# A change to a kernel

A Trainium2 kernel in Tile. Each change is traced through the code before it is run; then its result is given, and at the end why.

## The inputs

From the reference program:

~~~python
D_MODEL = 1024
BATCH = 1
SEQ = 1024
DEPTH = 2
PLE_DIM = 256
N_EVEN = (DEPTH + 1) // 2
N_ODD = DEPTH // 2
SSD_HEADS = 16
SSD_HEAD_DIM = 64
SSD_INNER = SSD_HEADS * SSD_HEAD_DIM
SSD_GROUPS = 2
SSD_HPG = SSD_HEADS // SSD_GROUPS
SSD_STATE = 128
SSD_CONV = 4
SSD_CHUNK = 128
SSD_XBC = SSD_INNER + 2 * SSD_GROUPS * SSD_STATE
SC_DIM = 1024
SC_CONV = 3
MIX_IN = SSD_INNER + SSD_XBC + SSD_HEADS + 3 * SC_DIM
MIX_OUT = SSD_INNER + SC_DIM
ATTN_HEADS = 16
ATTN_KV_HEADS = 4
ATTN_GROUP = ATTN_HEADS // ATTN_KV_HEADS
ATTN_HEAD_DIM = 64
WINDOW = 128
ATTN_BLOCK = 128
QKV_DIM = (ATTN_HEADS + 2 * ATTN_KV_HEADS) * ATTN_HEAD_DIM
D_FF = ((8 * D_MODEL + 3 * 256 - 1) // (3 * 256)) * 256
ALPHA = (2 * DEPTH) ** 0.25
BETA = (8 * DEPTH) ** -0.25
LN_EPS = 1e-5
RMS_EPS = 1e-5
kernel_name = 'hybrid_ssd_shortconv_swa_deepnorm'
~~~

The reference program's inputs, by name, type and shape:

~~~text
x: float32 [1, 1024, 1024]
p: float32 [2, 1, 1024, 256]
w_in_mix: float32 [1, 1024, 5648]
ssd_conv_w: float32 [1, 4, 1536]
ssd_conv_b: float32 [1, 1536]
ssd_dt_bias: float32 [1, 16]
ssd_a_log: float32 [1, 16]
ssd_d: float32 [1, 16]
ssd_norm_w: float32 [1, 1024]
sc_conv_w: float32 [1, 3, 1024]
w_out_mix: float32 [1, 2048, 1024]
w_qkv: float32 [1, 1024, 1536]
b_qkv: float32 [1, 1536]
attn_sinks: float32 [1, 16]
w_o: float32 [1, 1024, 1024]
b_o: float32 [1, 1024]
ln_mix_g: float32 [2, 1024]
ln_mix_b: float32 [2, 1024]
w_ffn_gate: float32 [2, 1024, 2816]
w_ffn_up: float32 [2, 1024, 2816]
w_ffn_down: float32 [2, 2816, 1024]
ln_ffn_g: float32 [2, 1024]
ln_ffn_b: float32 [2, 1024]
w_ple: float32 [2, 256, 1024]
w_ple_gate: float32 [2, 1024, 1024]
b_ple_gate: float32 [2, 1024]
~~~

## The kernel

This version passes the check below. Parts that the changes do not touch are left out, as marked.

~~~python
from contextlib import ExitStack
import concourse.bass as bass
import concourse.tile as tile
from concourse import mybir
from concourse._compat import with_exitstack
F32 = mybir.dt.float32
F32R = mybir.dt.float32r
AF = mybir.ActivationFunctionType
ALU = mybir.AluOpType
AX = mybir.AxisListType
PSUM = bass.MemoryType.PSUM
P = 128
NT = 1024
HB = 512
KT = 8
MT = 8
LAG = 4
PLAG = 6
NFF = 22
NCH = 8
ALPHA = 4.0 ** 0.25
EPS = 1e-5
NEG = -1.0e30
_VEC = [("conv_w", 48), ("conv_b", 12), ("ssd_d", 8), ("norm_w", 8), ("sc_w", 24), ("b_q", 8), ("b_k", 2), ("b_o", 8),
        ("ln_mix_g", 16), ("ln_mix_b", 16), ("ln_ffn_g", 16), ("ln_ffn_b", 16), ("b_ple", 16)]
VC = {}
# ... lines 27 to 30 left out
NVEC = _n
RC = {"dt_bias": 0, "a_log": 16, "sinks": 32, "b_v": 48}
NROW = 48 + 256
@with_exitstack
def trunk(ctx: ExitStack, tc: tile.TileContext, xT, pT, w_in, w_dt, w_out, w_q, w_k, w_v, w_o, w_gate, w_up, w_down,
          w_pg, w_p, vecs, rows, consts, sel, out, dbg=None):
    nc = tc.nc
    V = nc.vector
    G = nc.gpsimd
    A = nc.scalar
    T = nc.tensor
    cpool = ctx.enter_context(tc.tile_pool(name="cpool", bufs=1))
    xpool = ctx.enter_context(tc.tile_pool(name="xpool", bufs=16))
    wpool = ctx.enter_context(tc.tile_pool(name="wpool", bufs=3))
    spool = ctx.enter_context(tc.tile_pool(name="spool", bufs=2))
    room = {}
    def open_rooms(*names):
        for n in names:
            c = ExitStack()
            kw = {"space": PSUM} if n.startswith("ps") else {"side": "right"}
            room[n] = c, c.enter_context(tc.tile_pool(name="room_" + n, bufs=8 if n == "r" else 1, reuse_waits="tile", **kw))
    def close_rooms(*names):
        for n in names:
            room.pop(n)[0].close()
    def pool(stack, name, bufs=1, side=None):
        return stack.enter_context(tc.tile_pool(name=name, bufs=bufs, side=side, reuse_waits="tile"))
    def bank(tag, name):
        if "ps8" in room:
            return room["ps8"][1].tile([P, HB], F32, tag="ps", name=name, bufs=8)
        return room["ps"][1].tile([P, HB], F32, tag=tag, name=name, bufs={"g": 2, "c": 1, "a": 3, "b": 2}[tag])
    gtags, gcount = ["g", "g", "c"], [0]
    cst = cpool.tile([P, 640], F32, name="cst")
    ident, tri, mask, ones = cst[:, 0:128], cst[:, 128:256], cst[:, 256:512], cst[:, 512:640]
    vec = cpool.tile([P, NVEC], F32, name="vec")
    row = cpool.tile([P, NROW], F32, name="row")
    mean = cpool.tile([P, P], F32, name="mean")
    mean_r = cpool.tile([P, P], F32R, name="mean_r")
    eps = cpool.tile([P, 1], F32, name="eps")
    V.memset(eps, EPS)
    cen = row[:, 0:32]
    def vcol(name, i):
        c = VC[name] + i
        return vec[:, c:c + 1]
    def hs(H):
        return slice(H * HB, (H + 1) * HB)
    def f4(pool, name, tag="f"):
        return (pool or room["r"][1]).tile([P, NT], F32, tag=tag, name=name)
    open_rooms("r", "ps")
    def x4(name, pool=None, tag="x"):
        return (pool or xpool).tile([P, 2, HB], F32R, tag=tag, name=name)
    def gps(name="g"):
        gcount[0] += 1
        return bank(gtags[gcount[0] % len(gtags)], name)
    def split(X, src, lo_eng=None):
        A.copy(X[:, 0, :], src)
        (lo_eng or V).tensor_sub(X[:, 1, :], src, X[:, 0, :].bitcast(F32))
    count = [0]
    wpools = [wpool]
    lo_eng = [V, G]
    def unit(ap, parts=1, at=None):
        k = count[0]
        count[0] += 1
        with tc.high_priority() if k >= 5 else ExitStack():
            st = spool.tile([P, KT, P], F32, tag="st", name="st")
            if at is None:
                wpools.append(wpools.pop(0))
            W = (at or wpools[-1]).tile([P, 2, KT, P], F32R, tag="w", name="W")
            for i in range(parts):
                ks = slice(i * KT // parts, (i + 1) * KT // parts)
                nc.sync.dma_start(st[:, ks], ap[:, ks])
                A.copy(W[:, 0, ks], st[:, ks])
                lo_eng[k % len(lo_eng)].tensor_sub(W[:, 1, ks], st[:, ks], W[:, 0, ks].bitcast(F32))
        return W
    def mm3(ps, W, i, X, first, last):
        T.matmul(ps, W[:, 0, i, :], X[:, 0, :], start=first, stop=False)
        T.matmul(ps, W[:, 0, i, :], X[:, 1, :], start=False, stop=False)
        T.matmul(ps, W[:, 1, i, :], X[:, 0, :], start=False, stop=last)
    def col(W, X, H, ps=None):
        ps = ps or gps()
        for i in range(KT):
            mm3(ps, W, i, X[i][H], i == 0, i == KT - 1)
        return ps
    def stt(out, in0, scalar, in1, op0, op1, eng=None):
        return (eng or V).scalar_tensor_tensor(out=out, in0=in0, scalar=scalar, in1=in1, op0=op0, op1=op1)
    def lag_order(n, lag):
        seq = []
        for i in range(n + lag):
            if i < n:
                seq.append((i, 0))
            if i >= lag:
                seq.append((i - lag, 1))
        return seq
    def dump(name, aps):
        if dbg is not None and name in dbg:
            for i, a in enumerate(aps):
                nc.sync.dma_start(dbg[name][i], a)
    class Norm:
        def __init__(self, pool, r, dst, g, b, base, X, new=None, centered=False):
            self.new, self.centered = new, centered
            self.pool, self.r, self.dst, self.g, self.b, self.base, self.X = pool, r, dst, g, b, base, X
            self.s, self.piv, self.q = {}, {}, {}
        def square(self, H, m):
            rm = self.r[m][:, hs(H)]
            if m == 0:
                self.q[H] = self.pool.tile([P, HB], F32, tag="lnq", name="lnq", bufs=2)
                A.activation(self.q[H], rm, AF.Square)
            else:
                sq = self.pool.tile([P, HB], F32, tag="lnt", name="lnt", bufs=2)
                A.activation(sq, rm, AF.Square)
                V.tensor_add(self.q[H], self.q[H], sq)
        def add(self, H, m):
            r, h = self.r, hs(H)
            if self.centered:
                return self.square(H, m)
            if m == 0:
                self.s[H] = self.pool.tile([P, HB], F32, tag="lns", name="lns", bufs=2)
            elif m == 1:
                V.tensor_add(self.s[H], r[0][:, h], r[1][:, h])
            elif m <= 3:
                V.tensor_add(self.s[H], self.s[H], r[m][:, h])
            if m == 3:
                sr = self.pool.tile([P, HB], F32R, tag="lnt", name="lnr", bufs=2)
                A.copy(sr, self.s[H])
                pp = bank("b", "lnp")
                T.matmul(pp, mean_r, sr, start=True, stop=True)
                self.piv[H] = pp
                stt(self.s[H], pp, -4.0, self.s[H], ALU.mult, ALU.add)
                for j in range(4):
                    V.tensor_sub(r[j][:, h], r[j][:, h], pp)
                    self.square(H, j)
            elif m > 3:
                V.tensor_sub(r[m][:, h], r[m][:, h], self.piv[H])
                self.square(H, m)
                V.tensor_add(self.s[H], self.s[H], r[m][:, h])
        def finish(self, H):
            r, h, X, dst = self.r, hs(H), self.X, self.dst
            rs = bank("a", "lnw")
            if self.centered:
                T.matmul(rs, mean, self.q[H], start=True, stop=True)
                sd = self.q[H]
                A.activation(sd, rs, AF.Sqrt, bias=eps)
                V.reciprocal(out=rs, in_=sd)
                return self.scale(H, rs)
            dl = bank("a", "lnd")
            T.matmul(dl, mean, self.s[H], start=True, stop=True)
            T.matmul(rs, mean, self.q[H], start=True, stop=True)
            d2 = self.pool.tile([P, HB], F32, tag="lnt", name="lnt", bufs=2)
            A.activation(d2, dl, AF.Square)
            sd = self.q[H]
            V.tensor_tensor(out=sd, in0=rs, in1=d2, op=ALU.subtract)
            A.activation(sd, sd, AF.Sqrt, bias=eps)
            for j in range(KT):
                V.tensor_sub(r[j][:, h], r[j][:, h], dl)
                if j == 3:
                    V.reciprocal(out=rs, in_=sd)
            self.scale(H, rs)
        def scale(self, H, rs):
            r, h, X, dst = self.r, hs(H), self.X, self.dst
            for j in range(KT):
                if dst[j] is None:
                    dst[j] = f4(None, f"r{j}")
                stt(r[j][:, h], r[j][:, h], vcol(self.g, self.base + j), rs, ALU.mult, ALU.mult)
                A.activation(dst[j][:, h], r[j][:, h], AF.Identity, bias=vcol(self.b, self.base + j))
                X[j][H] = self.new(j, H) if self.new else x4(f"x{j}{H}")
                split(X[j][H], dst[j][:, h], G if j % 2 == 0 else V)
    B11, B21, B22, T1, T3, T4, T2 = range(7)
    NPAIR = NFF // 2 - 1
    def ffn_half(w, H, X, sg, hC, means=None):
        wg, wu, f = w
        if means is None:
            pg = col(wg, X, H)
        else:
            pg, pm = gps(), bank("b", "xm")
            for i in range(KT):
                mm3(pg, wg, i, X[i][H], i == 0, i == KT - 1)
                for l in range(2):
                    T.matmul(pm, mean_r, X[i][H][:, l, :], start=i == l == 0, stop=i == KT - 1 and l == 1)
            xm, xmd = means
            A.activation(xm, pm, AF.Copy, scale=0.5)
            nc.gpsimd.dma_start(xmd[H], xm)
        with tc.high_priority():
            A.activation(sg, pg, AF.Silu)
        pu = col(wu, X, H)
        with tc.high_priority():
            V.tensor_tensor(out=sg, in0=sg, in1=pu, op=ALU.mult)
            nc.sync.dma_start(hC[H, f], sg)
    def ffn_first(layer, X, tp, norm, extra):
        hC = tc.dram_tile([2, 2, P, HB], F32, name=f"hC{layer}")
        xmd = tc.dram_tile([2, P, HB], F32, name=f"xm{layer}")
        wpools[:] = [wpool]
        w = [(unit(w_gate[layer, 0]), unit(w_up[layer, 0]), 0),
             (unit(w_gate[layer, 1]), unit(w_up[layer, 1], at=extra[0]), 1)]
        for i in range(2):
            ffn_half(w[i], 0, X, tp.tile([P, HB], F32, tag="sg", name="sg"), hC,
                     (tp.tile([P, HB], F32, tag="sg", name="xm"), xmd) if i == 0 else None)
            if i == 0:
                norm.finish(1)
        return w, hC, xmd, extra
    def ffn(layer, first, X, r, X2):
        w01, hC, xmd, (wq, cq) = first
        hT = tc.dram_tile([7, NPAIR, P, HB], F32, name=f"hT{layer}")
        xs = tc.dram_tile([KT, P, NT], F32, name=f"xs{layer}")
        c1 = ExitStack()
        f1 = pool(c1, "f1")
        ta = pool(c1, "ta", bufs=3)
        tb = pool(c1, "tb", bufs=4)
        def two(pl, name, tag="T"):
            return pl.tile([P, 2, 2, HB], F32R, tag=tag, name=name)
        def f2(name):
            return f1.tile([P, HB], F32, tag="s1", name=name, bufs=3)
        for w in w01:
            ffn_half(w, 1, X, f2("sg"), hC, (f2("xm"), xmd) if w is w01[0] else None)
        def centres(f):
            t = wq.tile([P, 2, KT, P], F32, tag="w", name="dc")
            nc.gpsimd.dma_start(t, w_down[layer, f:f + 2].rearrange("f p k c -> p f k c"))
            yield
            for i in range(2):
                A.activation(t[:, i], t[:, i], AF.Identity, scale=-1.0 / 1024.0, accum_out=cen[:, f + i:f + i + 1])
            if f:
                V.tensor_add(cen[:, NFF + f // 2 - 1:NFF + f // 2], cen[:, f:f + 1], cen[:, f + 1:f + 2])
        Ta, Tb = [], []
        for k in range(4):
            a, b = r[k], r[4 + k]
            nc.sync.dma_start(xs[k], a)
            nc.sync.dma_start(xs[4 + k], b)
        for k in range(4):
            a, b = r[k], r[4 + k]
            h0, h1 = slice(0, HB), slice(HB, NT)
            V.tensor_sub(a[:, h0], a[:, h1], a[:, h0])
            V.tensor_sub(a[:, h1], b[:, h1], a[:, h1])
            V.tensor_sub(b[:, h1], b[:, h1], a[:, h0])
            V.tensor_sub(b[:, h0], b[:, h0], b[:, h1])
            for src, pl, to, eng in ((b, tb, Tb, V), (a, ta, Ta, G)):
                if pl is ta and k == 3:
                    t = [x4(f"T{k}{i}") for i in range(2)]
                    for i in range(2):
                        split(t[i], src[:, hs(i)], eng)
                    to.append(t)
                    continue
                t = two(pl, f"T{k}")
                sv = src.rearrange("p (b n) -> p b n", b=2)
                A.copy(t[:, :, 0, :], sv)
                eng.tensor_sub(t[:, :, 1, :], sv, t[:, :, 0, :].bitcast(F32))
                to.append((t[:, 0], t[:, 1]))
        Bv = {B11: [X[k][0] for k in range(4)], B21: [X[4 + k][0] for k in range(4)], B22: [X[4 + k][1] for k in range(4)],
              T1: [t[0] for t in Ta], T3: [t[1] for t in Ta], T4: [t[0] for t in Tb], T2: [t[1] for t in Tb]}
        def cast_sub(W, src, eng=None):
            A.copy(W[:, 0], src)
            (eng or V).tensor_sub(W[:, 1], src, W[:, 0].bitcast(F32))
        def weights(ap0, ap1):
            with tc.high_priority():
                a = spool.tile([P, KT, P], F32, tag="st", name="st")
                nc.sync.dma_start(a, ap0)
                b = spool.tile([P, KT, P], F32, tag="st", name="st")
                nc.sync.dma_start(b, ap1)
                def w8(name):
                    return wpool.tile([P, 2, KT, P], F32R, tag="w", name=name)
                lo, hi = slice(0, 4), slice(4, 8)
                wA = w8("wA")
                cast_sub(wA, a)
                s1 = f2("s1").rearrange("p (k m) -> p k m", m=P)
                V.tensor_add(s1, b[:, lo], b[:, hi])
                V.tensor_sub(b[:, lo], a[:, lo], b[:, lo])
                V.tensor_sub(a[:, lo], s1, a[:, lo])
                V.tensor_sub(a[:, hi], a[:, hi], a[:, lo])
                wS = w8("wS")
                cast_sub(wS, a)
                wU = x4("wU", f1, "hc").rearrange("p l (k m) -> p l k m", m=P)
                cast_sub(wU, s1)
                wV = w8("wV")
                cast_sub(wV, b)
            return {B11: (wA, 0), B21: (wA, 4), T2: (wS, 0), B22: (wS, 4), T1: (wU, 0), T3: (wV, 0), T4: (wV, 4)}
        def prod(ps, Ws, which, first):
            W, o = Ws[which]
            for k in range(4):
                x = Bv[which][k]
                for j, (l, xl) in enumerate(((0, 0), (0, 1), (1, 0))):
                    T.matmul(ps, W[:, l, o + k, :], x[:, xl, :], start=first and k == 0 and j == 0, stop=k == 3 and j == 2,
                             skip_group_check=True)
        def seven(Ws, kind):
            c1_, c2_ = f4(None, "c1"), f4(None, "c2")
            h0, h1 = slice(0, HB), slice(HB, NT)
            def hp(f, *a, **k):
                with tc.high_priority():
                    f(*a, **k)
            x, y, z = bank("a", "px"), bank("a", "py"), bank("a", "pz")
            prod(x, Ws, B11, True)
            hp(A.copy, c1_[:, h0], x)
            prod(y, Ws, B21, True)
            hp(V.tensor_add, c1_[:, h0], c1_[:, h0], y)
            prod(x, Ws, T2, False)
            hp(A.copy, c1_[:, h1], x)
            prod(z, Ws, T1, True)
            hp(A.copy, c2_[:, h1], z)
            prod(x, Ws, T3, False)
            hp(V.tensor_add, c2_[:, h1], c2_[:, h1], x)
            if kind == "swap":
                prod(x, Ws, T4, False)
                prod(z, Ws, B22, False)
            else:
                prod(z, Ws, B22, False)
            hp(V.tensor_add, c1_[:, h1], c1_[:, h1], z)
            if kind != "swap":
                prod(x, Ws, T4, False)
            return c1_, c2_, x
        def load_t(src):
            t = f4(xpool, "tf", "x").rearrange("p (b n) -> p b n", b=2)
            nc.gpsimd.dma_start(t, src.rearrange("b p n -> p b n"))
            return t
        cs = centres(0)
        for q in range(NPAIR):
            f = 2 * q + 2
            h0, h1 = slice(0, HB), slice(HB, NT)
            cs = centres(f) if q else cs
            next(cs)
            g1, g2, px = seven(weights(w_gate[layer, f], w_gate[layer, f + 1]), "")
            with tc.high_priority():
                A.activation(g1, g1, AF.Silu)
                A.activation(g2[:, h1], g2[:, h1], AF.Silu)
                A.activation(g2[:, h0], px, AF.Silu)
            next(cs, None)
            if q == 0:
                cs = centres(f)
                next(cs)
            u1, u2, px = seven(weights(w_up[layer, f], w_up[layer, f + 1]), "")
            if q == NPAIR - 1:
                early = [[load_t(hT[w, i:i + 2]) for i in (0, 2)] for w in (B11, B21)]
            with tc.high_priority():
                V.tensor_tensor(out=u2[:, h0], in0=g2[:, h0], in1=px, op=ALU.mult)
            next(cs, None)
            V.tensor_tensor(out=u2[:, h1], in0=u2[:, h1], in1=g2[:, h1], op=ALU.mult)
            V.tensor_tensor(out=u1, in0=u1, in1=g1, op=ALU.mult)
            def keep(t, at, n=2):
                nc.sync.dma_start(hT[at:at + n, q].rearrange("b p n -> p b n"), t.rearrange("p (b n) -> p b n", n=HB))
            keep(u2, B21)
            keep(u1[:, h0], B11, 1)
            n1, n2 = f4(xpool, "n1", "x"), f4(xpool, "n2", "x")
            V.tensor_sub(n1[:, h0], u1[:, h1], u1[:, h0])
            V.tensor_sub(n1[:, h1], u2[:, h1], u1[:, h1])
            V.tensor_sub(n2[:, h1], u2[:, h1], n1[:, h0])
            V.tensor_sub(n2[:, h0], u2[:, h0], n2[:, h1])
            keep(n1, T1)
            keep(n2, T4)
        c1.close()
        cq.close()
        close_rooms("r")
        c2 = ExitStack()
        fe = pool(c2, "fe")
        wraw = pool(c2, "wraw", bufs=4)
        ft = pool(c2, "ft")
        lnp = pool(c2, "lnp", side="right")
        chunks = [(0, 4), (4, 4), (8, 2)]
        rr = [f4(ft if m == KT - 1 else xpool, f"rr{m}", "rl" if m == KT - 1 else "x") for m in range(KT)]
        def residuals(ms, rx, xm):
            for m in ms:
                t = rx.pop(0)
                V.tensor_sub(t, t, xm)
                stt(rr[m], t, ALPHA, rr[m], ALU.mult, ALU.add)
        turn = [0]
        def t8(name):
            i = turn[0] % 6
            turn[0] += 1
            return (fe if i < 2 else ft).tile([P, 2, 2, HB], F32R, tag="t", name=name, bufs=2 if i < 2 else 4)
        def split_t(st):
            t = t8("tt")
            with tc.high_priority():
                A.copy(t[:, :, 0], st)
                V.tensor_sub(t[:, :, 1], st, t[:, :, 0].bitcast(F32))
            return t
        x8 = {}
        def new(j, H):
            if j % 2 == 0:
                x8[H] = wraw.tile([P, 2, 2, HB], F32R, tag="wr", name=f"x{j}{H}") if H == 1 and j >= 4 else t8(f"x{j}{H}")
            return x8[H][:, j % 2]
        norm = Norm(lnp, rr, rr, "ln_ffn_g", "ln_ffn_b", 8 * layer, X2, new, True)
        touched = set()
        def add(m, H, ps):
            o = rr[m][:, hs(H)]
            with tc.high_priority():
                if (m, H) in touched:
                    V.tensor_tensor(out=o, in0=o, in1=ps, op=ALU.add)
                else:
                    A.copy(o, ps)
            touched.add((m, H))
        for ch, (q0, n) in enumerate(chunks):
            kps = range(n // 2)
            def w8(src, name, kp, which):
                W = wpool.tile([P, 2, KT, P], F32R, tag="w", name=name)
                w = W.rearrange("p l (k m) c -> p l k m c", k=2)
                if len(src.shape) == 3:
                    src = src.rearrange("p (k m) c -> p k m c", k=2)
                if which in (T3, B22):
                    A.copy(w[:, 0], src)
                    V.tensor_sub(w[:, 1], src, w[:, 0].bitcast(F32))
                    return W
                for i in range(2):
                    f = 2 * (q0 + 2 * kp + i) + 2
                    c = NFF + f // 2 - 1 if which == T1 else f if which == B11 else f + 1
                    c = cen[:, c:c + 1]
                    A.activation(w[:, 0, i], src[:, i], AF.Identity, bias=c)
                    stt(w[:, 1, i], src[:, i], c, w[:, 0, i].bitcast(F32), ALU.add, ALU.subtract)
                return W
            def direct(kp, j):
                with tc.high_priority():
                    st = spool.tile([P, KT, P], F32, tag="st", name="st")
                    for i in range(2):
                        src = w_down[layer, 2 * (q0 + 2 * kp + i) + 2 + j].rearrange("p (m e) c -> p m e c", e=2)[:, :, 0, :]
                        nc.sync.dma_start(st[:, 4 * i:4 * i + 4], src)
                    return w8(st, "wd", kp, (B11, B21)[j])
            raws, s1s = [], []
            def raw_load():
                with tc.high_priority() if ch else ExitStack():
                    v = {}
                    for j in (0, 1) if ch else (1, 0):
                        for kp in kps:
                            t = wraw.tile([P, 2, KT, P], F32, tag="wr", name="wr")
                            for i in range(2):
                                (nc.sync if ch else nc.gpsimd).dma_start(t[:, i], w_down[layer, 2 * (q0 + 2 * kp + i) + 2 + j])
                            v[kp, j] = t.rearrange("p k (m e) c -> p k m e c", e=2)
                    raws.extend([(v[kp, 0], v[kp, 1]) for kp in kps])
            def left(kp, which):
                a, b = raws[kp]
                a11, a21, a12, a22 = a[:, :, :, 0, :], a[:, :, :, 1, :], b[:, :, :, 0, :], b[:, :, :, 1, :]
                if which == T2:
                    s1s.append(xpool.tile([P, 2, 4, P], F32, tag="x", name="s1"))
                    V.tensor_add(s1s[kp], a21, a22)
                    V.tensor_sub(a21, a11, a21)
                    V.tensor_sub(a11, s1s[kp], a11)
                    return a11
                if which == B22:
                    V.tensor_sub(a12, a12, a11)
                return {T1: s1s[kp], T3: a21, B22: a12, T4: a22}[which]
            xb, yb = [bank("a", f"dx{p}") for p in range(4)], None
            raw_load()
            rx = []
            for step, which in enumerate((B11, B21, T2, T1, T3, B22, T4)):
                into_x = step % 2 == 0
                if step in (1, 3):
                    yb = [bank("a", f"dy{p}") for p in range(4)]
                bs = xb if into_x else yb
                fresh = step in (0, 1, 3)
                for kp in kps:
                    if step == 0 or step == 1 and ch:
                        W = direct(kp, step)
                    elif step == 1:
                        with tc.high_priority():
                            W = w8(raws[kp][step][:, :, :, 0, :], "wd", kp, which)
                    else:
                        with tc.high_priority():
                            W = w8(left(kp, which), "wd", kp, which)
                    q = q0 + 2 * kp
                    tt = split_t(early[step][kp] if ch == 0 and step < 2 else load_t(hT[which, q:q + 2]))
                    for i in range(2):
                        kk = 2 * kp + i
                        t = tt[:, i]
                        for p in range(4):
                            for j, (l, xl) in enumerate(((0, 0), (0, 1), (1, 0))):
                                T.matmul(bs[p], W[:, l, 4 * i + p, :], t[:, xl, :], start=fresh and kk == 0 and j == 0,
                                         stop=kk == n - 1 and j == 2, skip_group_check=True)
                if ch == 1:
                    residuals([[], [0], [1], [2], [3], [4, 5], [6, 7]][step], rx, xm)
                    for m in [[0], [1], [2], [3], [4, 5], [6, 7], []][step]:
                        rx.append(f4(xpool, "rx", "x"))
                        nc.gpsimd.dma_start(rx[-1], xs[m])
                elif ch == 0 and step == 6:
                    xm = f4(xpool, "xm", "x")
                    nc.gpsimd.dma_start(xm.rearrange("p (h n) -> p h n", h=2), xmd.rearrange("h p n -> p h n"))
                for p in range(4):
                    for m, H in {B11: [(0, 0)], B21: [(0, 0)], T2: [(0, 1)], T1: [(1, 1)], T3: [(1, 1)], B22: [(0, 1)], T4: [(1, 0)]}[which]:
                        add(2 * p + m, H, bs[p])
        loaded = ple_load(layer, wraw, t8)
        hh = [split_t(load_t(hC[H])) for H in range(2)]
        lo_eng[:] = [V]
        Wd = []
        for i in range(2):
            with tc.high_priority():
                st = spool.tile([P, KT, P], F32, tag="st", name="st")
                nc.sync.dma_start(st, w_down[layer, i])
                W = wpool.tile([P, 2, KT, P], F32R, tag="w", name="W")
                c = cen[:, i:i + 1]
                A.activation(W[:, 0], st, AF.Identity, bias=c)
                stt(W[:, 1], st, c, W[:, 0].bitcast(F32), ALU.add, ALU.subtract)
            Wd.append(W)
        for H in range(2):
            for m in range(MT):
                ps = bank("a", "dn")
                for i in range(2):
                    mm3(ps, Wd[i], m, hh[H][:, i], i == 0, i == 1)
                add(m, H, ps)
                with tc.high_priority() if H == 0 else ExitStack():
                    norm.add(H, m)
            if H == 0:
# ... lines 523 to 527 left out
    class As:
        def __init__(self, pool, tag):
            self.pool, self.tag = pool, tag
        def tile(self, shape, dtype, tag, name):
            return self.pool.tile(shape, dtype, tag=self.tag, name=name)
    pws = tc.dram_tile([2, KT, 2, P, HB], F32, name="pws")
    def ple_load(layer, wraw, t8):
        PX = []
        for kt in range(2):
            st = spool.tile([P, KT, P], F32, tag="st", name="st")
            nc.sync.dma_start(st, pT[layer, kt])
            sv = st.rearrange("p (h a) b -> p h (a b)", h=2)
            t = wraw.tile([P, 2, 2, HB], F32R, tag="wr", name=f"p{kt}")
            A.copy(t[:, :, 0], sv)
            G.tensor_sub(t[:, :, 1], sv, t[:, :, 0].bitcast(F32))
            PX.append((t[:, 0], t[:, 1]))
        Wp = []
        for i in range(2):
            st = spool.tile([P, KT, P], F32, tag="st", name="st")
            nc.sync.dma_start(st, w_p[layer, i])
            t = t8(f"wp{i}").rearrange("p a b n -> p a (b n)").rearrange("p a (k m) -> p a k m", m=P)
            A.copy(t[:, 0], st)
            G.tensor_sub(t[:, 1], st, t[:, 0].bitcast(F32))
            Wp.append((t[:, 0], t[:, 1]))
        return PX, Wp
    def ple_products(layer, PX, Wp, ms):
        for m in ms:
            t = f4(xpool, "pwt", "x")
            for H in range(2):
                pw = bank("a", "pw")
                hi, lo = Wp[m // 4]
                for i in range(2):
# ... lines 560 to 562 left out
                    T.matmul(pw, lo[:, k, :], PX[i][H][:, 0, :], start=False, stop=i == 1)
                A.copy(t[:, hs(H)], pw)
            nc.gpsimd.dma_start(pws[layer, m].rearrange("h p n -> p h n"), t.rearrange("p (h n) -> p h n", h=2))
    def ple(layer, r, X, tp, norm, newX, spill):
        W = {}
        def pieces(m):
            with tc.high_priority():
                st = spool.tile([P, KT, P], F32, tag="st", name="st")
                nc.sync.dma_start(st, w_pg[layer, m])
                hi, lo = [xpool.tile([P, KT, P], F32R, tag="x", name=n) for n in ("wh", "wl")]
                A.copy(hi, st)
                V.tensor_sub(lo, st, hi.bitcast(F32))
            return hi, lo
        for m in range(4):
            W[m] = pieces(m)
        for m, H in lag_order(MT, PLAG):
# ... lines 579 to 583 left out
            pw = tp.tile([P, HB], F32, tag="pw", name="pwt", bufs=2)
            nc.gpsimd.dma_start(pw, pws[layer, m, H])
            ps = bank("a", "pg")
            sg = tp.tile([P, HB], F32, tag="ft", name="sgm", bufs=2)
# ... lines 588 to 615 left out
    def residual(ra, m, pl, src):
        ra[m] = f4(pl, f"ra{m}")
        nc.sync.dma_start(ra[m], src)
    def out_proj(Ws, X, r, norm, lag, scale=1.0, then=None):
        W = {}
        for m, H in lag_order(MT, lag):
# ... lines 622 to 642 left out
    def empty():
        return [[None, None] for _ in range(KT)]
    X = empty()
    xf = [f4(None, f"xf{j}") for j in range(KT)]
    early = []
    for H in range(2):
# ... lines 649 to 656 left out
    YS = [None] * 8
    ysc = [None] * 8
    with ExitStack() as mctx:
        tcm = pool(mctx, "tcm")
        def t2(name):
            return tcm.tile([P, HB], F32, tag="t2", name=name, bufs=3)
# ... lines 663 to 667 left out
        cwh = ts.tile([P, 60], F32, name="cwh")
        V.tensor_scalar_mul(out=cwh, in0=vec[:, VC["conv_w"]:VC["conv_w"] + 60], scalar1=0.5)
        SEL = ts.tile([P, 8, P], F32R, name="SEL")
        A2 = ts.tile([P, NT], F32R, name="A2")
        V.memset(A2[:48].bitcast(F32), 0.0)
        def steps():
# ... lines 674 to 677 left out
            wst = ts.tile([P, KT, 16], F32, name="wst")
            nc.sync.dma_start(wst, w_dt)
            Wdt = ts.tile([P, KT, 32], F32R, name="Wdt")
# ... lines 681 to 685 left out
            dtT = [ts.tile([32, HB], F32, name="dtT", tag="h", bufs=3) for _ in range(2)]
# ... lines 687 to 695 left out
            def sm(name):
                return ts.tile([P, P], F32, name=name)
            def smt(name):
                return ts.tile([P, P], F32, tag="smt", name=name, bufs=4)
            def c16(ap):
                return ap.rearrange("p (c h) -> p c h", h=16)
            def b16(ap):
                return ap.unsqueeze(1).broadcast_to([P, 8, 16])
# ... lines 704 to 723 left out
            ea = ts.tile([P, 16], F32, name="ea")
# ... lines 725 to 744 left out
        BC = {}
# ... lines 746 to 761 left out
        def ssd(g):
# ... lines 763 to 765 left out
            for Q in range(4):
                xdt = ts.tile([P, 2, HB], F32, tag="xdt", name="xdt")
                cbm = ts.tile([P, 2, P], F32, tag="cbm", name="cbm", bufs=2)
                hin = [None, None]
                for ci in range(2):
# ... lines 771 to 777 left out
                    def hb(t):
                        return t[:, c * 16 + 8 * g:c * 16 + 8 * g + 8].unsqueeze(2).broadcast_to([P, 8, 64])
# ... lines 780 to 783 left out
                    if c < NCH - 1:
                        xw = ts.tile([P, HB], F32, tag="xw", name="xw")
                        V.tensor_tensor(out=xw.rearrange("p (h d) -> p h d", d=64), in0=v, in1=hb(dx), op=ALU.mult)
                        bp2 = bank("b", "bt")
                        T.transpose(bp2[:, 0:P], Bt_[:, cs], ident)
                        Btok = ts.tile([P, P], F32, tag="btok", name="btok", bufs=2)
                        A.copy(Btok, bp2[:, 0:P])
                        sp = bank("b", "st")
                        T.matmul(sp, Btok, xw, start=True, stop=True)
                        hn = ts.tile([P, HB], F32, tag="h", name="h", bufs=3)
                        if hprev is None:
                            A.copy(hn, sp)
                        else:
                            V.tensor_tensor(out=hn.rearrange("p (h d) -> p h d", d=64),
# ... lines 798 to 801 left out
                for p in range(4):
                    j = 4 * g + p
                    gp = bank("a", "seg")
                    for k in range(2):
                        hd = 8 * g + 2 * p + k
                        T.matmul(gp[:, k * 256:(k + 1) * 256], SEL[:48, j, 64 * k:64 * k + 1].broadcast_to([48, P]), A2[:48, qs],
                                 start=True, stop=True)
                    M = ts.tile([P, HB], F32, tag="m", name="m", bufs=3)
                    for k in range(2):
# ... lines 811 to 816 left out
                    V.tensor_tensor(out=M.rearrange("p (k q) -> p k q", k=2), in0=M.rearrange("p (k q) -> p k q", k=2),
                                    in1=cbm.rearrange("p c l -> p (c l)").unsqueeze(1).broadcast_to([P, 2, 256]), op=ALU.mult)
                    yd = bank("a", "yd")
                    for k in range(2):
                        for ci in range(2):
                            T.matmul(yd[64 * k:64 * k + 64, ci * P:(ci + 1) * P], xdt[:, ci, p * P + 64 * k:p * P + 64 * k + 64],
                                     M[:, k * 256 + ci * P:k * 256 + (ci + 1) * P], start=True, stop=True)
                    yo = bank("a", "yo")
                    lo = P if Q == 0 else 0
                    for ci in range(2):
                        if hin[ci] is not None:
                            T.matmul(yo[:, ci * P:(ci + 1) * P], hin[ci][:, p * P:(p + 1) * P],
                                     Ct_[:, (2 * Q + ci) * P:(2 * Q + ci + 1) * P], start=True, stop=True)
                    T.matmul(yo[:, 256:512], SEL[:48, j, :], A2[:48, qs], start=True, stop=True)
                    e2 = ts.tile([P, 256], F32, tag="e2", name="e2", bufs=2)
                    A.activation(e2, yo[:, 256:512], AF.Exp)
# ... lines 833 to 836 left out
        def group(g):
            if g == 0:
                YS[0:2] = xbc_tiles((0, 1), early)
            for j in range(2 if g == 0 else 0, 4):
                if j == 3 and g == 0:
                    BC["dt"] = steps()
                YS[4 * g + j] = xbc_tiles((4 * g + j,))[0]
            BC[g] = (xbc_tiles((8 + g,))[0], xbc_tiles((10 + g,))[0])
        group(0)
        lo_eng[:] = [G]
        ssd(0)
        group(1)
        ssd(1)
        for j in range(8):
            if j == 2:
                sctx.close()
                ysp = pool(mctx, "ysp", bufs=6)
            Wc, Wh, Wb = unit(w_in[28 + j]), unit(w_in[36 + j]), unit(w_in[20 + j])
            pre = f4(prep, "spre")
            o = f4(bcp[0] if j < 2 else ysp, f"ysc{j}")
            ysc[j] = o
            for H in range(2):
                pc = col(Wc, X, H)
                t = t2("c")
                A.copy(t, pc)
                ph = col(Wh, X, H)
                V.tensor_tensor(out=pre[:, hs(H)], in0=t, in1=ph, op=ALU.mult)
                acc = o[:, hs(H)]
                A.activation(acc, pre[:, hs(H)], AF.Copy, scale=vcol("sc_w", j * 3 + 2))
                for s in (1, 2):
                    lo, hi = max(H * HB, s), (H + 1) * HB
                    stt(o[:, lo:hi], pre[:, lo - s:hi - s], vcol("sc_w", j * 3 + 2 - s), o[:, lo:hi], ALU.mult, ALU.add)
                pb = col(Wb, X, H)
                V.tensor_tensor(out=acc, in0=acc, in1=pb, op=ALU.mult)
        dump("ysc", ysc)
        lo_eng[:] = [V, G]
        prectx.close()
        rctx = ExitStack()
        rp = pool(rctx, "racc0", bufs=8, side="right")
        ra = [None] * 8
        XY = empty()
        XS = empty()
        def split_sc(j):
            for H in range(2):
                XS[j][H] = x4(f"sc{j}{H}")
                split(XS[j][H], ysc[j][:, hs(H)])
        def rms(g, q):
            for H in range(2):
                vp = bank("b", "rms")
                T.matmul(vp, ones, q[H], start=True, stop=True)
                A.activation(q[H], vp, AF.Sqrt, bias=eps, scale=1.0 / 512.0)
                V.reciprocal(out=q[H], in_=q[H])
                for jj in range(4):
                    m = 4 * g + jj
                    y = YS[m][:, hs(H)]
                    stt(y, y, vcol("norm_w", m), q[H], ALU.mult, ALU.mult)
        for g in range(2):
            q = [tcm.tile([P, HB], F32, tag="rq", name="rq", bufs=2) for _ in range(2)]
            for jj in range(4):
                m = 4 * g + jj
                W = unit(w_in[m])
                residual(ra, m, rp, xT[m].rearrange("p a b -> p (a b)"))
                zps = [col(W, X, H) for H in range(2)]
                if m == 7:
                    for j in range(8):
                        split_sc(j)
                for H in range(2):
                    th = t2("zt")
                    A.activation(th, zps[H], AF.Tanh, scale=0.5)
                    stt(th, th, 1.0, zps[H], ALU.add, ALU.mult)
                    y = YS[m][:, hs(H)]
                    stt(y, th, 0.5, y, ALU.mult, ALU.mult)
                    if jj == 0:
# ... lines 910 to 917 left out
    def phase(name, rctx):
        c, cq = ExitStack(), ExitStack()
        wq = pool(cq, name + "q")
        w2 = pool(c, name + "w", bufs=2)
        Tp = pool(c, name + "t")
        wpools[:] = [wpool] * 3 + [wq] + [w2] * 2
        def leave():
            rctx.close()
            c.close()
            wpools[:] = [wpool]
        return Tp, leave, (wq, cq)
    Tp, leave, extra = phase("f0", rctx)
    for j in range(8):
        for H in range(2):
            XY[j][H] = x4(f"y{j}{H}")
            split(XY[j][H], YS[j][:, hs(H)], G if j % 3 == 2 else V)
    r = [None] * 8
    X = empty()
# ... lines 936 to 941 left out
    X = ffn_ple(0, first, X, r, xmid, True)
    def attend(m, t, jj, q, kh, kl, vt, o, ta):
        s = ta.tile([P, 2, 2, 256], F32, tag="s", name="s", bufs=3)
        sm = ta.tile([P, 3, 2, 2], F32, tag="sm", name="sm", bufs=4)
# ... lines 946 to 964 left out
        V.tensor_tensor(out=es, in0=sk, in1=nm, op=ALU.subtract)
        V.tensor_scalar_mul(out=nm, in0=nm, scalar1=-1.0)
# ... lines 967 to 971 left out
        V.tensor_tensor(out=den, in0=den, in1=es, op=ALU.add)
        V.reciprocal(out=den, in_=den)
# ... lines 974 to 976 left out
        pt = [ta.tile([P, 4, P], F32, tag="pt", name="pt", bufs=3) for _ in range(2)]
# ... lines 978 to 993 left out
    with ExitStack() as actx:
# ... lines 995 to 999 left out
        for t in range(2):
            W = unit(w_k[t])
            kh = [ta.tile([P, NT], F32R, name=f"kh{t}{i}") for i in range(2)]
            kl = [ta.tile([P, NT], F32R, name=f"kl{t}{i}") for i in range(2)]
# ... lines 1004 to 1014 left out
        vt = ta.tile([P, 8, 256], F32, name="vt")
# ... lines 1016 to 1026 left out
        O = []
        lo_eng[:] = [G]
        for m in range(MT):
            t = m // 4
            W = unit(w_q[m])
            o = f4(None, f"o{m}")
            O.append(o)
            for H in range(2):
                ps = col(W, X, H)
                q = ta.tile([P, 2, HB], F32R, tag="q", name="q", bufs=2)
# ... lines 1037 to 1044 left out
        XO = empty()
# ... lines 1046 to 1055 left out
    X = empty()
    def reload(m):
        residual(ra, m, rp, xmid[m])
        with tc.high_priority():
            A.activation(ra[m], ra[m], AF.Identity, scale=ALPHA, bias=vcol("b_o", m))
# ... lines 1061 to 1069 left out
    def cols(w):
        k, m = w.shape
        return np.ascontiguousarray(w.reshape(k // P, P, m // P, P).transpose(2, 1, 0, 3))
    def rws(w):
        k, m = w.shape
        return np.ascontiguousarray(w.reshape(k // P, P, m // P, P))
    def fcols(v):
        return v.reshape(-1, P).T
# ... lines 1078 to 1125 left out
_ARGS = ["xT", "pT", "w_in", "w_dt", "w_out", "w_q", "w_k", "w_v", "w_o", "w_gate", "w_up", "w_down", "w_pg", "w_p",
         "vecs", "rows", "consts", "sel"]
def build(d, dbg_names=()):
    import concourse.bacc as _bacc
    nc = _bacc.Bacc("TRN2", target_bir_lowering=False, num_devices=1)
    arrays, args = {}, []
    for name in _ARGS:
        arrays[f"in_{name}"] = d[name]
        args.append(nc.dram_tensor(f"in_{name}", d[name].shape, F32, kind="ExternalInput").ap())
    args.append(nc.dram_tensor("out_0_dram", (KT, P, NT), F32, kind="ExternalOutput").ap())
    dbg = {n: nc.dram_tensor("dbg_" + n, (KT, P, NT), F32, kind="ExternalOutput").ap() for n in dbg_names}
    with tile.TileContext(nc) as tc:
        trunk(tc, *args, dbg=dbg)
    return nc, arrays
def kernel(**inputs):
    import numpy as np
    from concourse.bass_utils import run_bass_kernel_spmd as _run
    nc, arrays = build(_layout(inputs))
    res = _run(nc, [arrays], core_ids=[0])
    o = res.results[0]["out_0_dram"]
    return np.ascontiguousarray(np.asarray(o).reshape(1024, NT).T).reshape(1, NT, 1024)
~~~

## The check

Each version is built for the chip and then run in the instruction-level simulator with its race detector on. The run must end, and the outputs must be finite and agree with the reference within bounds. A version can fail by a data race, a semaphore race, a deadlock, NaN or inf, wrong values, a read of memory that it has not written, or a refusal by the build. The simulator fills memory that was never written with NaN and refuses most reads of bytes that still belong to an earlier tile. Tile gives a tile its slot at its first write; tiles of one tag take their slots in the order in which the code first writes them, while other ready work may be reordered; a deadlock over slots is found when the kernel is built.

## Change 1, to the kernel above

~~~diff
--- before.py
+++ after.py
@@ -197,7 +197,7 @@
     NPAIR = NFF // 2 - 1
     def ffn_half(w, H, X, sg, hC, means=None):
         wg, wu, f = w
-        if means is None:
+        if True:
             pg = col(wg, X, H)
         else:
             pg, pm = gps(), bank("b", "xm")
~~~

### Trace

1. The diff has one hunk, in `ffn_half`: `if means is None:` becomes `if True:`. The `else` branch becomes dead. It held `pg, pm = gps(), bank("b", "xm")`, the `mm3` loop into `pg`, two `mean_r` matmuls per `i` into `pm`, `A.activation(xm, pm, AF.Copy, scale=0.5)`, and `nc.gpsimd.dma_start(xmd[H], xm)`. Touched: the PSUM tile `pm` from `bank("b", "xm")`, tile `xm` under tags `sg` (pool `tp`) and `s1` (pool `f1`), and DRAM tile `xmd`.

2. Is `pg` still formed correctly? `col(wg, X, H)` takes `ps = ps or gps()` and runs `mm3(ps, W, i, X[i][H], i == 0, i == KT - 1)` for i = 0..7. That is the same 24 matmuls into a tile from the same `gps()`, with start at i = 0 and stop at i = 7. `gcount` rises by one per call, as before. This part closes: `pg` has the same value, and `sg` and `hC[H, f]` follow unchanged.

3. Calls with `means` set: in `ffn_first`, i = 0 passes `(tp.tile([P, HB], F32, tag="sg", name="xm"), xmd)` with H = 0. In `ffn`, `w is w01[0]` passes `(f2("xm"), xmd)` with H = 1. These were the only two calls that reached the `else` branch, one for `xmd[0]` and one for `xmd[1]`. Both `xm` tiles are still created by `tile()`, but now nothing writes or reads them.

4. Does an unused tile trouble the slots? A tile gets its slot at its first write, so neither `xm` claims a slot. Tag `sg` then carries only the `sg` tiles, and tag `s1` (bufs 3) carries the `sg` tiles and the `s1` tiles of `weights`. Fewer claimants add no wait cycle. The removed PSUM tile `pm` goes with its own evacuation `A.activation(xm, pm, ...)`, so no other tile waits for it. No deadlock is shown here.

5. Who else writes `xmd`? It is created by `xmd = tc.dram_tile([2, P, HB], F32, name=f"xm{layer}")`, a separate tile per layer. The printed writer was only `nc.gpsimd.dma_start(xmd[H], xm)` inside the dead branch. `ffn_first` returns it in `w, hC, xmd, extra`, and `ffn` unpacks it by `w01, hC, xmd, (wq, cq) = first`. `ffn_ple` is partly left out, but it receives `first` and the tuple is handed on; no printed line there writes it.

6. Is `xmd` read? In `ffn`, the chunk loop goes over `chunks = [(0, 4), (4, 4), (8, 2)]`. At ch = 0, step = 6 the code reaches `elif ch == 0 and step == 6:`, which makes `xm = f4(xpool, "xm", "x")` and issues `nc.gpsimd.dma_start(xm.rearrange("p (h n) -> p h n", h=2), xmd.rearrange("h p n -> p h n"))`. The condition does not depend on `means`. The read covers all 2 x 128 x 512 fp32 elements, and none of them was written. The read is certain in each layer.

7. Could the values be harmless or unused? At ch = 1, `residuals([[], [0], [1], [2], [3], [4, 5], [6, 7]][step], rx, xm)` runs. Step 0 has an empty list. Step 1 handles m = 0: `V.tensor_sub(t, t, xm)` and then `stt(rr[m], t, ALPHA, rr[m], ...)`. By step 6 all eight m are done. So `xm` enters every `rr[m]`, which feeds the centred norm and the output. Unwritten DRAM filled with NaN would make every residual NaN.

8. Which class is met first: the read of unwritten memory, or NaN further on? The DMA reads a DRAM tile before any arithmetic touches it. The stated simulator rule is that never-written memory holds NaN, and that most reads of bytes that still belong to an earlier tile are refused. The read itself is of unwritten memory, the cause of whatever NaN follows. The check names such a read as a failure of its own. A tile read with no preceding write also has no slot assignment by a first write, so the build or the simulator may stop at that access; either outcome is the same fault.

9. Other places: `mean_r` is still used by `Norm.add` at m == 3, so it stays live. `norm.finish(1)` under `if i == 0:` in `ffn_first` remains and uses banks of tag `a` only. `dump` is not involved. The hC reads `load_t(hC[H])` still have both writers, `hC[H, 0]` and `hC[H, 1]`. No race is introduced, since the removed lines contained no ordering that other data needed.

10. Ranking: the certain fault on every schedule is the load of `xmd` at ch = 0, step 6, with both of its writers gone. NaN in `rr[m]` at ch = 1 would be its consequence only if the run got past that load. Wrong finite values would need defined contents in `xmd`, which no printed line supplies. The forecast is a failure as a read of memory that was never written, with NaN as the nearest alternative label.

Verdict before the run: it reads memory that it has not written, or goes out of bounds (chance of passing: 2 in 100).

### Result

The version produced NaN or inf.

~~~text
NonfiniteError: xm0_5467 has 131072 nan elements, 100%
~~~

## Why change 1 failed

Another version passed the same check. Against the failing version (the hunks that bear on the fault; 7 others are left out):

~~~diff
--- before.py
+++ after.py
@@ -195,19 +195,9 @@
                 split(X[j][H], dst[j][:, h], G if j % 2 == 0 else V)
     B11, B21, B22, T1, T3, T4, T2 = range(7)
     NPAIR = NFF // 2 - 1
-    def ffn_half(w, H, X, sg, hC, means=None):
+    def ffn_half(w, H, X, sg, hC):
         wg, wu, f = w
-        if True:
-            pg = col(wg, X, H)
-        else:
-            pg, pm = gps(), bank("b", "xm")
-            for i in range(KT):
-                mm3(pg, wg, i, X[i][H], i == 0, i == KT - 1)
-                for l in range(2):
-                    T.matmul(pm, mean_r, X[i][H][:, l, :], start=i == l == 0, stop=i == KT - 1 and l == 1)
-            xm, xmd = means
-            A.activation(xm, pm, AF.Copy, scale=0.5)
-            nc.gpsimd.dma_start(xmd[H], xm)
+        pg = col(wg, X, H)
         with tc.high_priority():
             A.activation(sg, pg, AF.Silu)
         pu = col(wu, X, H)
@@ -337,33 +318,39 @@
             t = f4(xpool, "tf", "x").rearrange("p (b n) -> p b n", b=2)
             nc.gpsimd.dma_start(t, src.rearrange("b p n -> p b n"))
             return t
-        cs = centres(0)
+        xsum = wq.tile([P, 2, NT], F32, tag="w", name="xsum")
+        def token_sum(q):
+            acc, new = xsum[:, 0], xsum[:, 1]
+            if 1 < q <= KT:
+                G.tensor_add(acc, acc, new)
+            if q < KT:
+                nc.gpsimd.dma_start(new if q else acc, xs[q])
+            elif q == KT:
+                for H in range(2):
+                    pm = bank("a", "xm")
+                    T.matmul(pm, mean, acc[:, hs(H)], start=True, stop=True)
+                    A.copy(new[:, hs(H)], pm)
+                nc.gpsimd.dma_start(xmd.rearrange("h p n -> p h n"), new.rearrange("p (h n) -> p h n", h=2))
         for q in range(NPAIR):
             f = 2 * q + 2
             h0, h1 = slice(0, HB), slice(HB, NT)
-            cs = centres(f) if q else cs
-            next(cs)
             g1, g2, px = seven(weights(w_gate[layer, f], w_gate[layer, f + 1]), "")
             with tc.high_priority():
                 A.activation(g1, g1, AF.Silu)
                 A.activation(g2[:, h1], g2[:, h1], AF.Silu)
                 A.activation(g2[:, h0], px, AF.Silu)
-            next(cs, None)
-            if q == 0:
-                cs = centres(f)
-                next(cs)
             u1, u2, px = seven(weights(w_up[layer, f], w_up[layer, f + 1]), "")
             if q == NPAIR - 1:
                 early = [[load_t(hT[w, i:i + 2]) for i in (0, 2)] for w in (B11, B21)]
             with tc.high_priority():
                 V.tensor_tensor(out=u2[:, h0], in0=g2[:, h0], in1=px, op=ALU.mult)
-            next(cs, None)
             V.tensor_tensor(out=u2[:, h1], in0=u2[:, h1], in1=g2[:, h1], op=ALU.mult)
             V.tensor_tensor(out=u1, in0=u1, in1=g1, op=ALU.mult)
             def keep(t, at, n=2):
                 nc.sync.dma_start(hT[at:at + n, q].rearrange("b p n -> p b n"), t.rearrange("p (b n) -> p b n", n=HB))
             keep(u2, B21)
             keep(u1[:, h0], B11, 1)
+            token_sum(q)
             n1, n2 = f4(xpool, "n1", "x"), f4(xpool, "n2", "x")
             V.tensor_sub(n1[:, h0], u1[:, h1], u1[:, h0])
             V.tensor_sub(n1[:, h1], u2[:, h1], u1[:, h1])
~~~

The message names `xm0_5467`, which matches the DRAM tile `name=f"xm{layer}"` of layer 0. Its size is 2 x 128 x 512 = 131072 elements, so all of it is NaN.

`if True:` makes the branch holding `nc.gpsimd.dma_start(xmd[H], xm)` dead, and that was the only printed writer for both halves. The load `nc.gpsimd.dma_start(xm.rearrange(...), xmd.rearrange(...))` at `ch == 0 and step == 6` stays. The rule is in the check's text: the simulator fills unwritten memory with NaN. Here the message reports the tile's content as non-finite, not as an unwritten read.

The repair cures it. `token_sum(q)` loads `xs[0]` at q = 0 and `xs[1]` at q = 1. It adds one tile at each q from 2 to 8, which is seven adds for eight tiles. At q = 8 it multiplies both halves by `mean` and writes all of `xmd`. `NPAIR` is 10, so q reaches 8 before the down phase reads.

A chip would be harmed too (not run). `residuals` subtracts `xm`, and `Norm(..., new, True)` takes the `centered` path, which removes no mean. Whatever bytes DRAM held would therefore enter the result.

The trace in hindsight. The cause was right, but the kind of failure was not: NaN was reported, while step 10 put first "a read of memory that was never written", with NaN only second. Steps 5 to 7 decided the cause: the only printed writer gone, an unconditional load, and a use in `residuals`.

Step 8 is false where it lets a missing slot stop the build at that access: the version built, and the simulator reported 131072 NaN elements in `xm0_5467`. That the simulator may stop at the access is not refuted, since the message names the tile that the load reads. Its "either outcome is the same fault" holds for the cause but not for the label, since the check lists NaN separately and the result was NaN. That choice was a guess about the checker.

Step 5 rested partly on the left-out `ffn_ple`; the wholly NaN tile settles that no writer there supplied the data.

To carry over. When a change makes a branch dead, list every DRAM tile that branch wrote and look for a remaining writer before each unconditional load. In this simulator such a fully unwritten DRAM tile was reported as NaN under the tile's own name.
